# A change to a kernel

A Trainium2 kernel in raw Bass. Each change is traced through the code before it is run; then its result is given, and at the end why.

## The inputs

From the reference program:

~~~python
D_MODEL = 1024
BATCH = 1
SEQ = 256
DEPTH = 2
N_MIXERS = 2
N_CONV_LAYERS = (DEPTH + 1) // 2
N_ATTN_LAYERS = DEPTH // 2
D_FF = 2816
CONV_WIDTH = 3
HEAD_DIM = 64
N_HEADS = D_MODEL // HEAD_DIM
DILATION_GROUPS = ((128, 1), (512, 4), (2048, 16))
N_GROUPS = len(DILATION_GROUPS)
BLOCK = 128
N_BUCKETS = 32
MAX_EXACT = N_BUCKETS // 2
MAX_DISTANCE = 2048
RMS_EPS = 1e-6
NEG_INF = -1e30
DEPTH_2 = 1
RET_HEADS = 4
RET_DK = 128
RET_DV = D_MODEL // RET_HEADS
GDN_HEADS = 4
GDN_DK = 128
GDN_DV = D_MODEL // GDN_HEADS
CHUNK = 64
CONV_K = 4
N_GROUPS_2 = 4
EXPERTS_PER_GROUP = 4
TOP_K = 2
D_FF_EXPERT = 512
ROPE_BASE = 10000.0
NORM_EPS = 1e-6
L2_EPS = 1e-6
N_MOD = 6
RET_QK = RET_HEADS * RET_DK
RET_V = RET_HEADS * RET_DV
GDN_QK = GDN_HEADS * GDN_DK
GDN_V = GDN_HEADS * GDN_DV
IN_WIDTHS = (RET_QK, RET_QK, RET_V, RET_V, GDN_QK, GDN_QK, GDN_V, GDN_V, GDN_HEADS, GDN_HEADS, D_MODEL, D_MODEL)
D_IN = sum(IN_WIDTHS)
F32 = jnp.float32
_drawn_inputs = setup_inputs
def setup_inputs(seed=0):
    out = dict(first_inputs(seed))
    for name, value in second_inputs(seed + 1).items():
        if name != "x":
            out[name + "_2"] = value
    return out
def setup_inputs(seed=0):
    import zlib
    import numpy as np
    out = dict(_drawn_inputs(seed))
    spreads = {}
    factors = {'attn_q_gain': 7.848,
     'attn_k_gain': 7.566,
     'mod_b_2': 4.138,
     'norm_mix_w_2': 8.0,
     'gdn_a_log_2': 4.455,
     'gdn_dt_bias_2': 3.543,
     'gdn_norm_w_2': 8.0,
     'norm_ffn_w_2': 8.0,
     'b_group_2': 8.0,
     'b_router_2': 33.427}
    for name, (base, spread) in spreads.items():
        noise = np.random.default_rng([zlib.crc32(name.encode()), seed]).standard_normal(out[name].shape)
        drawn = base * np.exp(spread * noise) if base else spread * noise
        out[name] = jnp.asarray(drawn.astype(out[name].dtype))
    for name, factor in factors.items():
        out[name] = (out[name] * factor).astype(out[name].dtype)
    return out
~~~

## The kernel

This version passes the check below. Parts that the changes do not touch are left out, as marked.

~~~python
from contextlib import ExitStack
import numpy as np
import concourse.bass as bass
from concourse import mybir
F32 = mybir.dt.float32
F32R = mybir.dt.float32r
ALU = mybir.AluOpType
ACT = mybir.ActivationFunctionType
AX_X = mybir.AxisListType.X
P = 128
T = 256
TT = T // P
D = 1024
KT = D // P
D_FF = 2816
STEP_F = 256
N_FFN = D_FF // STEP_F
# ... lines 18 to 24 left out
RH, DK, DV = 4, 128, 256
# ... lines 26 to 28 left out
UNIT = 2048
STAGE, GATE_ROW_AT = 94576, 86384
RAW = 3
SPLIT = 3
U_FFN = 3 * N_FFN
U_CONV, U_ATT, U_MIX, U_OUT = 12, 36, 32, 4
U0 = {}
# ... lines 36 to 39 left out
    U0[_name] = _at
    _at += _n
COL = {}
# ... lines 43 to 45 left out
    COL[_name] = _at
# ... lines 47 to 49 left out
    COL[_name] = _at
    _at += _n
ROWS_B = _at - ROWS_A
N_COLS = _at
# ... lines 54 to 62 left out
def build(nc, a, out):
    with ExitStack() as ctx:
# ... lines 65 to 88 left out
        def S(name):
            name = COUNTER.get(name, name)
            if name not in sems:
                sems[name] = ctx.enter_context(nc.semaphore(name))
            return sems[name]
        def sb(name, shape, dt=F32, scope=ctx):
            return scope.enter_context(nc.sbuf_tensor(name, shape, dt))
        hi = [sb(f"hi{i}", [P, UNIT], F32R) for i in range(SPLIT)]
        lo = [sb(f"lo{i}", [P, UNIT], F32R) for i in range(SPLIT)]
        xT_hi = sb("xT_hi", [P, KT, T], F32R)
        xT_lo = sb("xT_lo", [P, KT, T], F32R)
# ... lines 100 to 104 left out
            hid0_hi, hid0_lo = sb("hid0_hi", [P, 4, T], F32R, sc), sb("hid0_lo", [P, 4, T], F32R, sc)
# ... lines 106 to 126 stand in the diff
        moe_rows = nc.dram_tensor("expert_rows", (2 * T, D), F32, kind="Internal")
        bias_vec = nc.dram_tensor("bias_by_distance", (ATT_G * HEADS, DIST), F32, kind="Internal")
        def ffn_memory(sc, tag):
            m = {}
            m["h_hi"] = [sb(f"{tag}_hhi{i}", [P, 2, T], F32R, sc) for i in range(2)]
            m["h_lo"] = [sb(f"{tag}_hlo{i}", [P, 2, T], F32R, sc) for i in range(2)]
            m["silu"] = [sb(f"{tag}_silu{i}", [P, 512], F32, sc) for i in range(2)]
# ... lines 134 to 141 stand in the diff
            bmask = sb("bmask", [ATT_G * HEADS, DIST], F32, sc)
            bvec = sb("bvec", [ATT_G * HEADS, DIST], F32, sc)
            mod_raw = [sb(f"modraw{i}", [P, 4, 512], F32, sc) for i in range(2)]
            mod_part = sb("modpart", [P, 512], F32, sc)
            mod_acc = sb("modacc", [P, 4, 512], F32, sc)
        with ExitStack() as sc:
            y_hi = sb("y_hi", [P, KT, T], F32R, sc)
            y_lo = sb("y_lo", [P, KT, T], F32R, sc)
# ... lines 150 to 173 left out
        with ExitStack() as sc:
            FM3 = ffn_memory(sc, "ffn3")
# ... lines 176 to 179 left out
        with ExitStack() as sc:
# ... lines 181 to 185 left out
            incl = sb("incl", [P, P], F32, sc)
# ... lines 187 to 198 stand in the diff
            dec = sb("dec", [P, TT, RH, P], F32, sc)
            amat = sb("amat", [P, TT, RH, P], F32, sc)
# ... lines 201 to 206 stand in the diff
            return x.rearrange("p (h d) -> p h d", h=RH)
# ... lines 208 to 225 left out
        with ExitStack() as sc:
# ... lines 227 to 250 left out
            order = sb("order", [P, 15], mybir.dt.int32, sc)
# ... lines 252 to 256 left out
        with ExitStack() as sc:
            sb("below_gate_row", [P, GATE_ROW_AT // 4], F32, sc)
            gate_row = sb("gate_row", [P, 2, D], F32, sc)
# ... lines 260 to 265 stand in the diff
            for dst, src in halves:
                sp.dma_start(dst, src).then_inc(S(f"raw_loaded{u % RAW}"), 16)
        done = set()
        def round_ahead(act, first, units=(0, 1)):
            for u in (first + i for i in units):
                round_unit(act, u)
                done.add(("a", u))
        def split_ahead(dve, first, units=(0, 1)):
            for u in (first + i for i in units):
                split_unit(dve, u)
                done.add(("s", u))
        def round_unit(act, u, it=None, per=0):
# ... lines 278 to 284 left out
        def split_unit(dve, u, it=None, per=0):
# ... lines 286 to 290 left out
        def pe_wait_unit(pe, u, it=None, per=0):
            pe.wait_ge(S("lo_ready"), u + 1 if it is None else it * per + (u + 1))
        def wait_used(eng, u, it=None, per=0):
            eng.wait_ge(S("pair_used"), u + 1 if it is None else it * per + (u + 1))
        def warm(n, bank):
            for _ in range(n):
                nc.tensor.matmul(ps[:, bank, 0:P], ones[:, :], ones[:, :], start=True, stop=True, skip_group_check=True)
        def product(dst, w_hi, w_lo, x_hi, x_lo, start, stop):
# ... lines 299 to 328 stand in the diff
            w_hi = hi[u % SPLIT][:, :].rearrange("p (k n) -> p k n", k=KT)
            w_lo = lo[u % SPLIT][:, :].rearrange("p (k n) -> p k n", k=KT)
            for k in range(KT):
                wait_pair(pe, turn, k)
                for f in range(2):
                    fs = slice(f * P, f * P + P)
                    last = product(ps[:, bank, f * T:f * T + T], w_hi[:, k, fs], w_lo[:, k, fs], xT_hi[:, k, :],
                                   xT_lo[:, k, :], k == 0 and f == 0, k == KT - 1)
            last.then_inc(S("pair_used"), 1)
# ... lines 338 to 352 stand in the diff
        def norm_dve(dve, n):
            for t in range(TT):
                dve.wait_ge(S("norm_rms"), 2 * n + t + 1)
# ... lines 356 to 362 stand in the diff
                for k in range(KT):
                    ins = nc.tensor.transpose(ps[:, TURN_BANK[n] + k // 2, (k % 2) * T + t * P:(k % 2) * T + t * P + P],
                                              src[:, t, k * P:k * P + P], ident[:, :])
                    if t == TT - 1:
                        ins.then_inc(S("turned"), 1)
        def turn_act(act, n, scale, shift):
            for k in range(KT):
                act.wait_ge(S("turned"), KT * n + 2 * (k // 2) + 2)
                src = ps[:, TURN_BANK[n] + k // 2, (k % 2) * T:(k % 2) * T + T]
                if scale is None:
                    ins = nc.scalar.activation(val[:, k, :], src, ACT.Copy)
                else:
                    ins = nc.scalar.activation(val[:, k, :], src, ACT.Identity, scale=scale[:, k:k + 1],
                                               bias=0.0 if shift is None else shift[:, k:k + 1])
                ins.then_inc(S("turned_val"), 1)
        def turn_dve(dve, n):
# ... lines 379 to 393 stand in the diff
                return self.u0 + (3 * j - 1 if j else 0)
            def out(self, j):
                return self.u0 + 3 * j + (4 if j < self.n - 1 else 2)
        PER = 6
# ... lines 398 to 403 left out
        def ffn_sp(sp, f, w_in, w_out, mod_src=None, mod_ring=None, mod_n=0):
# ... lines 405 to 422 left out
            def step(i, it):
# ... lines 424 to 427 left out
                if f.mod is not None and it is not None:
# ... lines 429 to 432 left out
                    for v in range(2):
                        sp.dma_start(mod_ring[b][:, :, v * 256:v * 256 + 256],
                                     src[:, :, bass.ds(it * 256 + vec[v] * D, 256)]).then_inc(S(f"mod_loaded{b}"), 16)
            ffn_loop(sp, f, step)
            load_out(f.n - 1, None)
        def ffn_act(act, f):
            m = f.mem
            def step(i, it):
# ... lines 441 to 464 stand in the diff
                dve.wait_ge(S(f"mod_loaded{b}"), it * 32 + (mod_n * 128 + 32))
                for k in range(4):
                    kk = 4 * b + k
                    src = mod_ring[b][:, k, :]
                    if k:
                        dve.wait_ge(S("mod_sum"), it * 6 + (mod_n * 24 + 3 * b + k))
# ... lines 471 to 474 left out
                    else:
                        dst = mod_part[:, :] if kk < KT - 1 else mod_acc[:, bass.ds(it, 1), :].rearrange("p a n -> p (a n)")
                        ins = nc.vector.scalar_tensor_tensor(dst, src, cs[:, kk:kk + 1], mod_part[:, :], ALU.mult, ALU.add)
                    ins.then_inc(S("mod_sum" if k < 3 else f"mod_free{b}"), 1)
            def step(i, it):
# ... lines 480 to 534 stand in the diff
            if t == 0:
# ... lines 536 to 572 stand in the diff
        def gates_pe(pe):
# ... lines 574 to 588 left out
        def add_gated(dve, last_unit, v, tmp, n, banks=ACC):
            dve.wait_ge(S("gate_row"), 4)
            for t in range(TT):
                wait_acc(dve, last_unit, t)
                for c in range(2):
# ... lines 594 to 600 stand in the diff
                load_unit(sp, u0 + m, halves_k(u0 + m, src[:, 2 * m:2 * m + 2, :], 2))
        def out_act(act, u0):
            for m in range(U_OUT):
                round_unit(act, u0 + m)
# ... lines 605 to 614 stand in the diff
            for i in range(4):
# ... lines 616 to 620 left out
        def conv_pe(pe, n):
# ... lines 622 to 625 left out
                    feat_unit(pe, U0["conv"] + 3 * i + part, CB[i][part], n if i == part == 0 else None)
# ... lines 627 to 633 stand in the diff
                if i:
                    act.wait_ge(S("conv_v"), i)
                nc.scalar.activation(c_sb[:, :, :].rearrange("p f t -> p (f t)"), ps[:, CB[i][1], :],
                                     ACT.Copy).then_inc(S("conv_c"), 1)
# ... lines 638 to 646 left out
        def conv_dve(dve):
# ... lines 648 to 679 left out
            for m in range(U_OUT):
# ... lines 681 to 688 stand in the diff
        LOG0, SUM_AT = 2, ATT_G * P
# ... lines 690 to 706 left out
        def bias_pe(pe):
            pe.wait_ge(S("bias_in"), 48)
            pe.wait_ge(S("cols_copied"), 2)
            nc.tensor.matmul(ps[0:ATT_G * HEADS, 2, 0:DIST], relb[:, :], onehot[:, :], start=True, stop=True).then_inc(S("bias_mm"), 1)
        def bias_dve(dve):
            dve.wait_ge(S("bias_mm"), 1)
            dve.wait_ge(S("bias_in"), 48)
            nc.vector.tensor_tensor(bvec[:, :], ps[0:ATT_G * HEADS, 2, 0:DIST], bmask[:, :], ALU.add).then_inc(S("bias_masked"), 1)
# ... lines 715 to 723 left out
        def att_pe(pe, n):
# ... lines 725 to 799 left out
# ... lines 800 to 817 stand in the diff
                        act.wait_ge(S("qk_ss"), q)
                    nc.scalar.activation(sqr[:, :, :], stage[q % 2][:, :, :], ACT.Square).then_inc(S("qk_sq"), 1)
                    act.wait_ge(S("qk_ss"), q + 1)
                    nc.scalar.activation(hrms[:, :], hss[:, :], ACT.Sqrt, bias=eps[:, 0:1], scale=1.0 / DH).then_inc(S("qk_rms"), 1)
# ... lines 822 to 847 left out
        def att_dve(dve, n):
# ... lines 849 to 920 left out
# ... lines 921 to 928 stand in the diff
            return sm[:, i, 0:n]
# ... lines 930 to 942 left out
        def mix_sp(sp):
# ... lines 944 to 947 left out
            for c, (_, col) in enumerate(CHUNKS):
                for half in range(2):
                    u = U0["mix"] + 8 + 2 * c + half
# ... lines 951 to 957 stand in the diff
            pool.dma_start(wab[:, :, :], a["w_in"].rearrange("o (k p) n -> p (o k) n", p=P)[:, :, GA:GA + 8]).then_inc(S("wab_in"), 16)
# ... lines 959 to 1468 left out
                    nc.vector.tensor_tensor(wab_lo[:, :, :], wab[:, :, :], wab_hi[:, :, :].bitcast(F32), ALU.subtract).then_inc(S("wab_lo"), 1)
# ... lines 1470 to 1477 left out
            def gate(c):
                kind = CHUNKS[c][0]
                half = int(kind[2])
                dst = (gg if kind[:2] == "gb" else gr)[:, :, half * 512:half * 512 + 512]
                dve.wait_ge(S("proj_copy"), 2 * c + 2)
                nc.vector.tensor_tensor(dst, dst, sig[:, :, :], ALU.mult).then_inc(S("sig_used"), 1)
# ... lines 1484 to 1728 left out
        BLOCKS, GUU, DNU, N_BLOCKS = {}, {}, {}, 0
# ... lines 1730 to 1778 left out
        def router_pool(pool):
            for dst, src in ((rw[:, :, 0:4], a["w_group"].rearrange("o (k p) n -> p (o k) n", p=P)),
# ... lines 1781 to 1784 left out
                pool.dma_start(dst, src).then_inc(S("router_const"), 16)
        def zero_pool(pool):
            nc.gpsimd.memset(zero[:, :], 0.0).then_inc(S("zero_set"), 1)
            pool.wait_ge(S("zero_set"), 1)
# ... lines 1789 to 1795 stand in the diff
# ... lines 1796 to 1875 left out
            def inner_hi(b):
                act.wait_ge(S("e_turned"), b + 1)
                nc.scalar.activation(inner(e_hi, hid0_hi, b), ps[:, 6, :].rearrange("p (k s) -> p k s", k=4), ACT.Copy).then_inc(S("e_hi"), 1)
# ... lines 1879 to 1973 left out
                then(nc.vector.tensor_reduce(R2("sm", 4)[:, t, :], epick[:, t, :, :].rearrange("p g e -> p e g"), AX_X, ALU.add))
# ... lines 1975 to 2044 left out
            def inner_lo(b):
                dve.wait_ge(S("e_hi"), b + 1)
                nc.vector.tensor_tensor(inner(e_lo, hid0_lo, b), ps[:, 6, :].rearrange("p (k s) -> p k s", k=4),
                                        inner(e_hi, hid0_hi, b).bitcast(F32), ALU.subtract).then_inc(S("e_lo"), 1)
# ... lines 2049 to 2322 left out
        def _(pool):
# ... lines 2324 to 2329 left out
            mix_pool(pool)
# ... lines 2331 to 2361 stand in the diff
            act.wait_ge(S("mod_scale"), 2)
# ... lines 2363 to 2368 left out
            moe_act(act)
# ... lines 2370 to 2387 stand in the diff
            norm_dve(dve, 1)
# ... lines 2389 to 2410 stand in the diff
            add_to_h(dve, F3.out(N_FFN - 1), 0.5)
# ... lines 2412 to 2429 left out
        def _(pe):
# ... lines 2431 to 2433 left out
            nc.tensor.transpose(ps[:, 2, 0:ROWS_A], rows_a[0:ROWS_A, :], ident[0:ROWS_A, 0:ROWS_A]).then_inc(S("tables_turned"), 1)
# ... lines 2435 to 2456 stand in the diff
            turn_norm(7, 8)
# ... lines 2458 to 2473 left out
    half = DK // 2
# ... lines 2475 to 2518 left out
~~~

## The check

Each version is built for the chip and then run in the instruction-level simulator with its race detector on. The run must end, and the outputs must be finite and agree with the reference within bounds. A version can fail by a data race, a semaphore race, a deadlock, NaN or inf, wrong values, a read of memory that it has not written, or a refusal by the build. The simulator fills memory that was never written with NaN and refuses most reads of bytes that still belong to an earlier tile.

## Change 1, to the kernel above

~~~diff
--- before.py
+++ after.py
@@ -106,21 +106,6 @@
         sb("w16_home", [P, 2 * TT * D])
         xn = w16[:, 0:TT * D].rearrange("p (t d) -> p t d", t=TT)
         val = w16[:, TT * D:2 * TT * D].rearrange("p (k t) -> p k t", k=KT)
-        cols = sb("cols", [P, N_COLS])
-        ident = sb("ident", [P, P])
-        ones = sb("ones", [P, P])
-        mirror = sb("mirror", [P, P])
-        eps = sb("eps", [P, 1])
-        root = sb("root", [P, 1])
-        ssq = sb("ssq", [P, TT])
-        rms = sb("rms", [P, TT])
-        rstd = sb("rstd", [P, TT])
-        modcol = sb("modcol", [P, 4, KT])
-        cs = sb("cs", [P, KT])
-        rw = sb("rw", [P, KT, 20])
-        rb = sb("rb", [P, 20])
-        io4 = sb("io4", [P, 4])
-        amix = sb("amix", [P, 2, KT])
         ps = ctx.enter_context(nc.psum_tensor("ps", [P, 8, 512], F32))
         GU = [(0, 1), (2, 3)]
         ACC = [4, 5, 6, 7]
@@ -134,8 +119,8 @@
             m["prod"] = [sb(f"{tag}_prod{i}", [P, 512], F32, sc) for i in range(2)]
             return m
         with ExitStack() as sc:
+            FM = ffn_memory(sc, "ffn")
             rows_a, rows_b = sb("rows_a", [P, P], F32, sc), sb("rows_b", [P, P], F32, sc)
-            FM = ffn_memory(sc, "ffn")
             zero = sb("zero", [P, D], F32, sc)
             onehot = sb("onehot", [BUCKETS, DIST], F32, sc)
             relb = sb("relb", [BUCKETS, ATT_G * HEADS], F32, sc)
@@ -187,12 +172,8 @@
             lev1 = sb("lev1", [P, P], F32, sc)
             levT = sb("levT", [P, LEVELS, P], F32, sc)
             gnw = sb("gnw", [P, DV], F32, sc)
-            sm = sb("sm", [P, 40, 8], F32, sc)
-            wab = sb("wab", [P, KT, 8], F32, sc)
             sig = sb("sig", [P, TT, 512], F32, sc)
             gab = sig[0:8, 0, 0:T]
-            wab_hi = sb("wab_hi", [P, KT, 8], F32R, sc)
-            wab_lo = sb("wab_lo", [P, KT, 8], F32R, sc)
             cossin = sb("cossin", [P, 2, TT, 64], F32, sc)
             dtab = sb("dtab", [P, RH, T], F32, sc)
             ldB = sb("ldB", [P, TT, RH, P], F32, sc)
@@ -201,6 +182,10 @@
             amatT = sb("amatT", [P, TT, RH, P], F32, sc)
             inv_all = sb("inv", [P, 2 * TT * RH * P], F32, sc)
             late = sb("late", [P, 2048], F32, sc)
+            sm = sb("sm", [P, 40, 8], F32, sc)
+            wab = sb("wab", [P, KT, 8], F32, sc)
+            wab_hi = sb("wab_hi", [P, KT, 8], F32R, sc)
+            wab_lo = sb("wab_lo", [P, KT, 8], F32R, sc)
         def sq4(x):
             return x.rearrange("p (t h n) -> p t h n", t=TT, h=RH)
         def by_head(x):
@@ -260,6 +245,21 @@
         sb("stage_home", [P, STAGE // 4])
         raw = [sb(f"raw{i}", [P, UNIT]) for i in range(RAW)]
         h = sb("h", [P, TT, D])
+        ident = sb("ident", [P, P])
+        ones = sb("ones", [P, P])
+        mirror = sb("mirror", [P, P])
+        rw = sb("rw", [P, KT, 20])
+        cols = sb("cols", [P, N_COLS])
+        eps = sb("eps", [P, 1])
+        root = sb("root", [P, 1])
+        ssq = sb("ssq", [P, TT])
+        rms = sb("rms", [P, TT])
+        rstd = sb("rstd", [P, TT])
+        modcol = sb("modcol", [P, 4, KT])
+        cs = sb("cs", [P, KT])
+        rb = sb("rb", [P, 20])
+        io4 = sb("io4", [P, 4])
+        amix = sb("amix", [P, 2, KT])
         def load_unit(sp, u, halves, it=None, per=0):
             if u >= RAW:
                 sp.wait_ge(S("lo_ready"), u - RAW + 1 if it is None else it * per + (u - RAW + 1))
@@ -299,30 +299,39 @@
             nc.tensor.matmul(dst, w_hi, x_hi, start=start, stop=False, skip_group_check=True)
             nc.tensor.matmul(dst, w_hi, x_lo, start=False, stop=False, skip_group_check=True)
             return nc.tensor.matmul(dst, w_lo, x_hi, start=False, stop=stop, skip_group_check=True)
-        def out_unit(pe, u, o_hi, o_lo, k0, first, last, it=None, per=0):
+        def out_unit(pe, u, o_hi, o_lo, k0, first, last, it=None, per=0, between=None):
             pe_wait_unit(pe, u, it, per)
             w_hi = hi[u % SPLIT][:, :].rearrange("p (k n) -> p k n", k=2)
             w_lo = lo[u % SPLIT][:, :].rearrange("p (k n) -> p k n", k=2)
             order = [(k, t) for t in range(TT) for k in range(2)] if last else [(k, t) for k in range(2) for t in range(TT)]
-            for k, t in order:
+            for step, (k, t) in enumerate(order):
                 for n in range(2):
+                    if between and (step, n) in between:
+                        between[step, n]()
                     ts, ns = slice(t * P, t * P + P), slice(n * 512, n * 512 + 512)
                     last_mm = product(ps[:, ACC[2 * t + n], :], o_hi[:, k0 + k, ts], o_lo[:, k0 + k, ts],
                                       w_hi[:, k, ns], w_lo[:, k, ns], first and k == 0, last and k == 1)
                 if last and (k, t) == (1, 0):
                     last_mm.then_inc(S("acc_tile0"), 1)
             last_mm.then_inc(S("pair_used"), 1)
-        def tok_unit(pe, u, half, banks, turn=None):
-            pe_wait_unit(pe, u)
+        def tok_unit(pe, u, half, banks, fresh=None, it=None, per=0):
+            pe_wait_unit(pe, u, it, per)
             w_hi = hi[u % SPLIT][:, :].rearrange("p (k n) -> p k n", k=4)
             w_lo = lo[u % SPLIT][:, :].rearrange("p (k n) -> p k n", k=4)
-            for k in range(4):
-                kk = 4 * half + k
-                wait_pair(pe, turn, kk)
-                for t in range(TT):
-                    ts = slice(t * P, t * P + P)
-                    last = product(ps[:, banks[t], :], xT_hi[:, kk, ts], xT_lo[:, kk, ts], w_hi[:, k, :],
-                                   w_lo[:, k, :], kk == 0, kk == KT - 1)
+            by_tile = fresh is not None
+            for t, k in [(t, k) for t in range(TT) for k in range(4)] if by_tile else [(t, k) for k in range(4) for t in range(TT)]:
+                kk, ts = 4 * half + k, slice(t * P, t * P + P)
+                if by_tile and k % 2 == 0:
+                    wait_tile_pair(pe, fresh, t, kk // 2)
+                last = product(ps[:, banks[t], :], xT_hi[:, kk, ts], xT_lo[:, kk, ts], w_hi[:, k, :],
+                               w_lo[:, k, :], kk == 0, kk == KT - 1)
+                if by_tile and half == 0 and fresh:
+                    if (t, k) == (0, 1):
+                        turn_tile(pe, fresh, 1, 0)
+                    if (t, k) == (1, 0):
+                        turn_tile(pe, fresh, 0, 1)
+                    if (t, k) == (1, 1):
+                        turn_tile(pe, fresh, 1, 1)
             last.then_inc(S("pair_used"), 1)
         def feat_unit(pe, u, bank, turn=None):
             pe_wait_unit(pe, u)
@@ -338,15 +347,23 @@
         def halves_k(u, src, nk):
             dst = raw[u % RAW][:, :].rearrange("p (k n) -> p k n", k=nk)
             return [(dst[:, 0:nk // 2, :], src[:, 0:nk // 2, :]), (dst[:, nk // 2:nk, :], src[:, nk // 2:nk, :])]
-        def norm_act(act, n):
-            if n == 0:
-                act.wait_ge(S("eps_set"), 1)
-            nc.scalar.activation(root[:, :], eps[:, :], ACT.Sqrt)
+        TURN_OF = {0: 0, 2: 2, 3: 3, 4: 4, 5: 6}
+        N_TURNS = 9
+        TURNED_BY_TILE = [i in TURN_OF.values() for i in range(N_TURNS)]
+        XT_AT = [sum(8 if TURNED_BY_TILE[j] else 4 for j in range(i)) for i in range(N_TURNS)]
+        XT_HI_AT = [sum(0 if TURNED_BY_TILE[j] else 4 for j in range(i)) for i in range(N_TURNS)]
+        X_AT = {1: 0, 6: 2, 7: 4}
+        def norm_sums_act(act, n):
             for t in range(TT):
                 if n:
-                    act.wait_ge(S("h_ready"), 2 * n - 1 + t)
+                    act.wait_ge(S("h_ready"), 4 * (n - 1) + 2 * t + 2)
                 else:
                     act.wait_ge(S(f"x_loaded{t}"), 16)
+                nc.scalar.activation(xn[:, t, :], h[:, t, :], ACT.Square, accum_out=ssq[:, t:t + 1]).then_inc(S("norm_sq"), 1)
+        def norm_act(act, n):
+            nc.scalar.activation(root[:, :], eps[:, :], ACT.Sqrt)
+            for t in range(TT):
+                act.wait_ge(S("h_ready"), 4 * (n - 1) + 2 * t + 2)
                 nc.scalar.activation(xn[:, t, :], h[:, t, :], ACT.Square, accum_out=ssq[:, t:t + 1]).then_inc(S("norm_sq"), 1)
                 act.wait_ge(S("norm_sq"), 2 * n + t + 1)
                 nc.scalar.activation(rms[:, t:t + 1], ssq[:, t:t + 1], ACT.Sqrt, bias=eps[:, 0:1], scale=1.0 / D).then_inc(S("norm_rms"), 1)
@@ -356,7 +373,65 @@
                 nc.vector.reciprocal(rstd[:, t:t + 1], rms[:, t:t + 1]).then_inc(S("norm_rstd"), 1)
                 dve.wait_ge(S("norm_rstd"), 2 * n + t + 1)
                 nc.vector.tensor_scalar(xn[:, t, :], h[:, t, :], rstd[:, t:t + 1], None, ALU.mult).then_inc(S("norm_x"), 1)
-        TURN_BANK = {n: 0 if n in (5, 7) else 4 for n in range(9)}
+        TILE_BANKS = {n: (4, 6, 4, 6) if n == 0 else (2, 4, 6, 2) for n in TURN_OF}
+        TILE_PARTS = [(half, t) for half in range(2) for t in range(TT)]
+        def tile_block(n, i, j):
+            return ps[:, TILE_BANKS[n][i] + j // 2, (j % 2) * P:(j % 2) * P + P]
+        def turn_tile(pe, n, t, half):
+            i = TILE_PARTS.index((half, t))
+            if n:
+                pe.wait_ge(S("h_ready"), 4 * (n - 1) + (4 if half else 2 * t + 1))
+            else:
+                pe.wait_ge(S(f"x_loaded{t}"), 16)
+            if i == 3 or n == 0 and i == 2:
+                pe.wait_ge(S("xT_ready"), XT_AT[TURN_OF[n]] + (4 if n == 0 and i == 3 else 2))
+            for j in range(4):
+                c = (4 * half + j) * P
+                ins = nc.tensor.transpose(tile_block(n, i, j), h[:, t, c:c + P], ident[:, :])
+                if j % 2:
+                    ins.then_inc(S("turned"), 1)
+        def tiles_act(act, n, gain):
+            for i, (half, t) in enumerate(TILE_PARTS):
+                ts = slice(t * P, t * P + P)
+                for pair in range(2):
+                    act.wait_ge(S("turned"), KT * TURN_OF[n] + 2 * i + pair + 1)
+                    for j in (2 * pair, 2 * pair + 1):
+                        k = 4 * half + j
+                        ins = nc.scalar.activation(xT_hi[:, k, ts], tile_block(n, i, j), ACT.Identity,
+                                                   scale=gain[:, k:k + 1], bias=0.0)
+                    ins.then_inc(S("turned_val"), 1)
+            if n == 0:
+                act.wait_ge(S("eps_set"), 1)
+            norm_sums_act(act, n)
+            act.wait_ge(S("norm_sq"), 2 * n + 2)
+            nc.scalar.activation(rms[:, :], ssq[:, :], ACT.Sqrt, bias=eps[:, 0:1], scale=1.0 / D).then_inc(S("norm_rms"), 2)
+        def tile_dve(dve, n, half, t, gain):
+            i, ts = TILE_PARTS.index((half, t)), slice(t * P, t * P + P)
+            for pair in range(2):
+                dve.wait_ge(S("turned_val"), KT * TURN_OF[n] + 2 * i + pair + 1)
+                for j in (2 * pair, 2 * pair + 1):
+                    k = 4 * half + j
+                    ins = nc.vector.scalar_tensor_tensor(xT_lo[:, k, ts], tile_block(n, i, j), gain[:, k:k + 1],
+                                                         xT_hi[:, k, ts].bitcast(F32), ALU.mult, ALU.subtract)
+                ins.then_inc(S("xT_ready"), 1)
+        def rstd_dve(dve, n):
+            dve.wait_ge(S("norm_rms"), 2 * n + 2)
+            nc.vector.reciprocal(rstd[:, :], rms[:, :]).then_inc(S("norm_rstd"), 2)
+        def add_and_turn_dve(dve, n, last_unit, factor, gain, next_unit):
+            split_ahead(dve, next_unit, (0,))
+            add_tile(dve, last_unit, factor, 0)
+            tile_dve(dve, n, 0, 0, gain)
+            add_tile(dve, last_unit, factor, 1)
+            tile_dve(dve, n, 0, 1, gain)
+            split_ahead(dve, next_unit, (1,))
+            tile_dve(dve, n, 1, 0, gain)
+            tile_dve(dve, n, 1, 1, gain)
+            rstd_dve(dve, n)
+        def wait_tile_pair(pe, n, t, pair):
+            pe.wait_ge(S("xT_ready"), XT_AT[TURN_OF[n]] + 4 * (pair // 2) + 2 * t + pair % 2 + 1)
+        def turn_ahead(pe, n):
+            return {(3, 0): lambda: turn_tile(pe, n, 0, 0)}
+        TURN_BANK = {n: 0 if n in (5, 7) else 4 for n in (1, 5, 7, 8)}
         def turn_pe(pe, n, src, ready, counts):
             for t in range(TT):
                 pe.wait_ge(S(ready), AT.get(ready, 0) + counts[t])
@@ -379,15 +454,15 @@
             for k in range(0, KT, 2):
                 dve.wait_ge(S("turned_val"), KT * n + k + 2)
                 nc.vector.tensor_copy(xT_hi[:, k:k + 2, :], val[:, k:k + 2, :]).then_inc(S("xT_hi_ready"), 1)
-                dve.wait_ge(S("xT_hi_ready"), KT // 2 * n + k // 2 + 1)
+                dve.wait_ge(S("xT_hi_ready"), XT_HI_AT[n] + k // 2 + 1)
                 nc.vector.tensor_tensor(xT_lo[:, k:k + 2, :], val[:, k:k + 2, :], xT_hi[:, k:k + 2, :].bitcast(F32),
                                         ALU.subtract).then_inc(S("xT_ready"), 1)
         def wait_pair(pe, n, k):
             if n is not None and k % 2 == 0:
-                pe.wait_ge(S("xT_ready"), KT // 2 * n + k // 2 + 1)
+                pe.wait_ge(S("xT_ready"), XT_AT[n] + k // 2 + 1)
         class Ffn:
-            def __init__(self, u0, base, n, mem, mod=None):
-                self.u0, self.base, self.n, self.mem, self.mod = u0, base, n, mem, mod
+            def __init__(self, u0, base, n, mem, norm, mod=None):
+                self.u0, self.base, self.n, self.mem, self.norm, self.mod = u0, base, n, mem, norm, mod
                 self.peel = 3 if n % 2 else 2
                 self.loops = (n - self.peel) // 2
             def ab(self, j):
@@ -441,24 +516,29 @@
                 round_unit(act, f.ab(i), it, PER)
                 round_unit(act, f.ab(i) + 1, it, PER)
                 if i:
-                    hidden(i - 1, it)
+                    gate(i - 1, it)
                     round_unit(act, f.out(i - 1), it, PER)
-            def hidden(j, it):
+                    inner_hi(i - 1, it)
+            def gate(j, it):
                 b = j % 2
-                J = f.base + j
                 wait_used(act, f.ab(j) + 1, it, PER)
-                if J >= 2:
-                    act.wait_ge(S("prod_ready"), J - 1 if it is None else it * 2 + (J - 1))
-                nc.scalar.activation(m["silu"][b][:, :], ps[:, GU[b][0], :], ACT.Silu).then_inc(S("silu_ready"), 1)
-                act.wait_ge(S("prod_ready"), J + 1 if it is None else it * 2 + (J + 1))
+                if j == 0:
+                    act.wait_ge(S("norm_rstd"), 2 * f.norm + 2)
+                for t in range(TT):
+                    nc.scalar.activation(m["silu"][b][:, t * 256:t * 256 + 256], ps[:, GU[b][t], 0:256], ACT.Silu,
+                                         scale=rstd[:, t:t + 1]).then_inc(S("silu_ready"), 1)
+            def inner_hi(j, it):
+                b, J = j % 2, f.base + j
+                act.wait_ge(S("hid_turned"), J + 1 if it is None else it * 2 + (J + 1))
                 if j >= 2:
                     wait_used(act, f.out(j - 2), it, PER)
-                nc.scalar.activation(m["h_hi"][b][:, :, :].rearrange("p k t -> p (k t)"), m["prod"][b][:, :],
+                nc.scalar.activation(m["h_hi"][b][:, :, :].rearrange("p k t -> p (k t)"), ps[:, GU[b][0], :],
                                      ACT.Copy).then_inc(S("hid_hi"), 1)
             ffn_loop(act, f, step)
-            hidden(f.n - 1, None)
+            gate(f.n - 1, None)
             round_unit(act, f.out(f.n - 1))
-        def ffn_dve(dve, f, mod_ring=None, mod_part=None, mod_acc=None, mod_n=0):
+            inner_hi(f.n - 1, None)
+        def ffn_dve(dve, f, mod_ring=None, mod_part=None, mod_acc=None, mod_n=0, after_first=None):
             m = f.mem
             def modulation(i, it):
                 b = i - f.peel
@@ -480,55 +560,61 @@
                 split_unit(dve, f.ab(i), it, PER)
                 split_unit(dve, f.ab(i) + 1, it, PER)
                 if i:
-                    hidden(i - 1, it)
+                    up(i - 1, it)
                     split_unit(dve, f.out(i - 1), it, PER)
+                    inner_lo(i - 1, it)
                 if f.mod is not None and it is not None:
                     modulation(i, it)
-            def hidden(j, it):
-                b = j % 2
-                J = f.base + j
-                dve.wait_ge(S("silu_ready"), J + 1 if it is None else it * 2 + (J + 1))
-                if J >= 2:
-                    dve.wait_ge(S("hid_lo"), J - 1 if it is None else it * 2 + (J - 1))
-                nc.vector.tensor_tensor(m["prod"][b][:, :], m["silu"][b][:, :], ps[:, GU[b][1], :], ALU.mult).then_inc(S("prod_ready"), 1)
+                if i == 0 and after_first:
+                    after_first(dve)
+            def up(j, it):
+                b, J = j % 2, f.base + j
+                if j == 0:
+                    dve.wait_ge(S("norm_rstd"), 2 * f.norm + 2)
+                for t in range(TT):
+                    c, done = slice(t * 256, t * 256 + 256), 2 * J + t + 1
+                    dve.wait_ge(S("silu_ready"), done if it is None else it * 4 + done)
+                    ins = nc.vector.scalar_tensor_tensor(m["prod"][b][:, c], ps[:, GU[b][t], 256:512], rstd[:, t:t + 1], m["silu"][b][:, c],
+                                                         ALU.mult, ALU.mult)
+                ins.then_inc(S("prod_ready"), 1)
+            def inner_lo(j, it):
+                b, J = j % 2, f.base + j
                 dve.wait_ge(S("hid_hi"), J + 1 if it is None else it * 2 + (J + 1))
                 if j >= 2:
                     wait_used(dve, f.out(j - 2), it, PER)
-                nc.vector.tensor_tensor(m["h_lo"][b][:, :, :].rearrange("p k t -> p (k t)"), m["prod"][b][:, :],
+                nc.vector.tensor_tensor(m["h_lo"][b][:, :, :].rearrange("p k t -> p (k t)"), ps[:, GU[b][0], :],
                                         m["h_hi"][b][:, :, :].rearrange("p k t -> p (k t)").bitcast(F32),
                                         ALU.subtract).then_inc(S("hid_lo"), 1)
             ffn_loop(dve, f, step)
-            hidden(f.n - 1, None)
+            up(f.n - 1, None)
             split_unit(dve, f.out(f.n - 1))
-        def ffn_pe(pe, f, turn=None):
+            inner_lo(f.n - 1, None)
+        def ffn_pe(pe, f, then=None, after_first=None):
             m = f.mem
             def step(i, it):
-                b = i % 2
                 if i >= 2:
-                    J = f.base + i
-                    pe.wait_ge(S("prod_ready"), J - 1 if it is None else it * 2 + (J - 1))
+                    output(i - 2, it)
                 for half in range(2):
-                    u = f.ab(i) + half
-                    pe_wait_unit(pe, u, it, PER)
-                    w_hi = hi[u % SPLIT][:, :].rearrange("p (k n) -> p k n", k=4)
-                    w_lo = lo[u % SPLIT][:, :].rearrange("p (k n) -> p k n", k=4)
-                    for k in range(4):
-                        kk = 4 * half + k
-                        wait_pair(pe, turn if i == 0 else None, kk)
-                        for g in range(2):
-                            for ft in range(2):
-                                cs_ = slice(g * 256 + ft * P, g * 256 + ft * P + P)
-                                last = product(ps[:, GU[b][g], ft * T:ft * T + T], w_hi[:, k, cs_], w_lo[:, k, cs_],
-                                               xT_hi[:, kk, :], xT_lo[:, kk, :], kk == 0 and ft == 0, kk == KT - 1)
-                    last.then_inc(S("pair_used"), 1)
-                if i:
-                    output(i - 1, it)
-            def output(j, it):
+                    tok_unit(pe, f.ab(i) + half, half, GU[i % 2], f.norm if i == 0 else None, it, PER)
+                    if i and half == 0:
+                        inner_turn(i - 1, it)
+                if i == 0 and after_first:
+                    after_first(pe)
+            def inner_turn(j, it):
+                b, J = j % 2, f.base + j
+                pe.wait_ge(S("prod_ready"), J + 1 if it is None else it * 2 + (J + 1))
+                for k in range(2):
+                    for t in range(TT):
+                        c = t * 256 + k * P
+                        last = nc.tensor.transpose(ps[:, GU[b][0], k * T + t * P:k * T + t * P + P], m["prod"][b][:, c:c + P], ident[:, :])
+                last.then_inc(S("hid_turned"), 1)
+            def output(j, it, between=None):
                 J = f.base + j
                 pe.wait_ge(S("hid_lo"), J + 1 if it is None else it * 2 + (J + 1))
-                out_unit(pe, f.out(j), m["h_hi"][j % 2], m["h_lo"][j % 2], 0, j == 0 and it is None, j == f.n - 1, it, PER)
+                out_unit(pe, f.out(j), m["h_hi"][j % 2], m["h_lo"][j % 2], 0, j == 0, j == f.n - 1, it, PER, between)
             ffn_loop(pe, f, step)
-            output(f.n - 1, None)
+            output(f.n - 2, None, {(2, 0): lambda: inner_turn(f.n - 1, None)})
+            output(f.n - 1, None, then)
         LAST_OUT = [U0["ffn0"] + U_FFN - 1, U0["conv_out"] + U_OUT - 1, U0["ffn1"] + U_FFN - 1, U0["ffn2"] + U_FFN - 1,
                     U0["att_out"] + U_OUT - 1, U0["ffn3"] + U_FFN - 1, U0["mix_out"] + U_OUT - 1, U0["moe"] + 3 * N_MOE - 1]
         def wait_acc(eng, last_unit, t):
@@ -536,37 +622,41 @@
                 eng.wait_ge(S("acc_tile0"), LAST_OUT.index(last_unit) + 1)
             else:
                 wait_used(eng, last_unit)
+        def add_tile(dve, last_unit, factor, t):
+            wait_acc(dve, last_unit, t)
+            for n in range(2):
+                hs = h[:, t, n * 512:n * 512 + 512]
+                nc.vector.scalar_tensor_tensor(hs, ps[:, ACC[2 * t + n], :], factor, hs, ALU.mult, ALU.add).then_inc(S("h_ready"), 1)
         def add_to_h(dve, last_unit, factor):
             for t in range(TT):
-                wait_acc(dve, last_unit, t)
-                for n in range(2):
-                    hs = h[:, t, n * 512:n * 512 + 512]
-                    ins = nc.vector.scalar_tensor_tensor(hs, ps[:, ACC[2 * t + n], :], factor, hs, ALU.mult, ALU.add)
-                ins.then_inc(S("h_ready"), 1)
-        F0 = Ffn(U0["ffn0"], 0, N_FFN, FM, mod=0)
-        F1 = Ffn(U0["ffn1"], N_FFN, N_FFN, FM, mod=1)
-        F2 = Ffn(U0["ffn2"], 2 * N_FFN, N_FFN, FM)
-        F3 = Ffn(U0["ffn3"], 3 * N_FFN, N_FFN, FM3, mod=3)
+                add_tile(dve, last_unit, factor, t)
+        F0 = Ffn(U0["ffn0"], 0, N_FFN, FM, 0, mod=0)
+        F1 = Ffn(U0["ffn1"], N_FFN, N_FFN, FM, 2, mod=1)
+        F2 = Ffn(U0["ffn2"], 2 * N_FFN, N_FFN, FM, 3)
+        F3 = Ffn(U0["ffn3"], 3 * N_FFN, N_FFN, FM3, 5, mod=3)
+        MOD_BANK = (3, 7)
         def mod_cols_pe(pe, n):
             pe.wait_ge(S("mod_free1"), 4 * (n + 1))
+            if n:
+                pe.wait_ge(S("h_ready"), 12)
             for v in range(2):
                 for k in range(KT):
                     c = v * 256 + (k % 2) * P
-                    last = nc.tensor.matmul(ps[:, 3, v * KT + k:v * KT + k + 1], mod_acc[:, k // 2, c:c + P], ones[:, 0:1],
+                    last = nc.tensor.matmul(ps[:, MOD_BANK[n], v * KT + k:v * KT + k + 1], mod_acc[:, k // 2, c:c + P], ones[:, 0:1],
                                             start=(v == 0 and k == 0), stop=True, skip_group_check=True)
             last.then_inc(S("mod_turned"), 1)
         def mod_cols_dve(dve, n):
             dve.wait_ge(S("mod_turned"), n + 1)
             for v in range(2):
                 b = COL["modb"] + MOD_PAIR[n][v] * KT
-                nc.vector.tensor_tensor(modcol[:, 2 * n + v, :], ps[:, 3, v * KT:v * KT + KT], cols[:, b:b + KT],
+                nc.vector.tensor_tensor(modcol[:, 2 * n + v, :], ps[:, MOD_BANK[n], v * KT:v * KT + KT], cols[:, b:b + KT],
                                         ALU.add).then_inc(S("mod_cols"), 1)
             dve.wait_ge(S("mod_cols"), 2 * n + 2)
             b = COL[("nmix2", "nffn2")[n]]
             nc.vector.scalar_tensor_tensor(amix[:, n, :], modcol[:, 2 * n + 1, :], 1.0, cols[:, b:b + KT], ALU.add,
                                            ALU.mult).then_inc(S("mod_scale"), 1)
         def gates_sp(sp):
-            sp.wait_ge(S("h_ready"), 10)
+            sp.wait_ge(S("h_ready"), 20)
             for v in range(2):
                 vec = MOD_PAIR[3][v]
                 sp.dma_start(modb_row[:, v, :], a["mod_b"][:, vec * D:vec * D + D]).then_inc(S("gate_bias"), 16)
@@ -594,7 +684,7 @@
                     nc.vector.tensor_tensor(tmp[:, t, c * 512:c * 512 + 512], ps[:, banks[2 * t + c], :],
                                             gate_row[:, v, c * 512:c * 512 + 512], ALU.mult).then_inc(S("gated"), 1)
                 dve.wait_ge(S("gated"), 4 * n + 2 * t + 2)
-                nc.vector.tensor_tensor(h[:, t, :], h[:, t, :], tmp[:, t, :], ALU.add).then_inc(S("h_ready"), 1)
+                nc.vector.tensor_tensor(h[:, t, :], h[:, t, :], tmp[:, t, :], ALU.add).then_inc(S("h_ready"), 2)
         def out_sp(sp, u0, w):
             src = w.rearrange("(k p) n -> p k n", p=P)
             for m in range(U_OUT):
@@ -605,10 +695,10 @@
         def out_dve(dve, u0):
             for m in range(U_OUT):
                 split_unit(dve, u0 + m)
-        def out_pe(pe, u0, o_hi, o_lo, turn=None):
+        def out_pe(pe, u0, o_hi, o_lo, turn, then):
             for m in range(U_OUT):
                 wait_pair(pe, turn, 2 * m)
-                out_unit(pe, u0 + m, o_hi, o_lo, 2 * m, m == 0, m == U_OUT - 1)
+                out_unit(pe, u0 + m, o_hi, o_lo, 2 * m, m == 0, m == U_OUT - 1, between=then if m == U_OUT - 1 else None)
         CB = [(0, 1, 2), (3, 4, 5), (6, 7, 0), (1, 2, 3)]
         def conv_sp(sp):
             src = a["conv_w_in"].rearrange("o (k p) n -> p (o k) n", p=P)
@@ -627,7 +717,8 @@
             pe.wait_ge(S("conv_y"), 3)
             for m in range(U_OUT):
                 pe.wait_ge(S("conv_lo"), m + 1)
-                out_unit(pe, U0["conv_out"] + m, y_hi, y_lo, 2 * m, m == 0, m == U_OUT - 1)
+                out_unit(pe, U0["conv_out"] + m, y_hi, y_lo, 2 * m, m == 0, m == U_OUT - 1,
+                         between=turn_ahead(pe, 2) if m == U_OUT - 1 else None)
         def conv_act(act):
             def copy(i):
                 wait_used(act, U0["conv"] + 3 * i + 1)
@@ -681,8 +772,7 @@
                 split_unit(dve, U0["conv_out"] + m)
                 if m == 1:
                     mix(3)
-            split_ahead(dve, U0["ffn1"])
-            add_to_h(dve, U0["conv_out"] + 3, 1.0)
+            add_and_turn_dve(dve, 2, U0["conv_out"] + 3, 1.0, cols[:, COL["ffn2"]:COL["ffn2"] + KT], U0["ffn1"])
         NCH = 6 * ATT_G
         def is_qk(ch):
             return ch % 6 < 4
@@ -800,18 +890,20 @@
             warm(BRIDGE_TURN, 3)
             turn_pe(pe, n + 1, att_o, "att_half", (2, 2))
             warm(BRIDGE_TURN, 7)
-            out_pe(pe, U0["att_out"], xT_hi, xT_lo, n + 1)
+            out_pe(pe, U0["att_out"], xT_hi, xT_lo, n + 1, turn_ahead(pe, 5))
         def att_act(act, n):
             def post(ch):
                 u = U0["att"] + 2 * ch
                 wait_used(act, u + 1)
                 g, c = ch // 6, ch % 6
                 q = qk_index(ch)
+                if ch == 0:
+                    act.wait_ge(S("norm_rstd"), 2 * n + 2)
                 if is_qk(ch) and q >= 2:
                     act.wait_ge(S("qk_norm"), q - 1)
                 for t in range(TT):
                     dst = stage[q % 2][:, t, :] if is_qk(ch) else vt[:, g, t, (c - 4) * 512:(c - 4) * 512 + 512]
-                    nc.scalar.activation(dst, ps[:, 2 * (ch % 2) + t, :], ACT.Copy).then_inc(S("qkv_copy"), 1)
+                    nc.scalar.activation(dst, ps[:, 2 * (ch % 2) + t, :], ACT.Identity, scale=rstd[:, t:t + 1], bias=0.0).then_inc(S("qkv_copy"), 1)
                 if is_qk(ch):
                     act.wait_ge(S("qkv_copy"), 2 * ch + 2)
                     if q:
@@ -921,8 +1013,7 @@
             half_out(1)
             turn_dve(dve, n + 1)
             out_dve(dve, U0["att_out"])
-            split_ahead(dve, U0["ffn3"])
-            add_to_h(dve, U0["att_out"] + 3, 1.0)
+            add_and_turn_dve(dve, 5, U0["att_out"] + 3, 1.0, cols[:, COL["ffn2"] + KT:COL["ffn2"] + 2 * KT], U0["ffn3"])
         (RSS, RRMS, RRSTD, QSS0, QSS1, QRMS0, QRMS1, QRSTD0, QRSTD1, BETA, ALOG, DTB, EA, GX, GABS, GEXP, DEN, REC, SFR,
          SQ, POLY, LNP, RELU, SP_, LD, GC, GL, EGC, GLD, EGL, BG, OSS, ORMS, ORSTD) = range(34)
         def row(i, n=8):
@@ -951,7 +1042,7 @@
                     load_unit(sp, u, halves_k(u, src[:, 4 * half:4 * half + 4, col:col + 512], 4))
             out_sp(sp, U0["mix_out"], a["w_out"].rearrange("o k n -> (o k) n"))
         def mix_pool(pool):
-            pool.wait_ge(S("h_ready"), 12)
+            pool.wait_ge(S("h_ready"), 24)
             for i in range(2):
                 nc.gpsimd.memset(xpad[i][:, :, 0:GDN_TAPS - 1], 0.0).then_inc(S("gd_pad"), 1)
             pool.wait_ge(S("gate_sum"), 1)
@@ -1789,7 +1880,7 @@
             for i in range(2 * TT):
                 pool.dma_start(moe_rows.ap()[i * P:i * P + P, :], zero[:, :]).then_inc(S("rows_zeroed"), 16)
         def moe_pool(pool):
-            pool.wait_ge(S("h_ready"), 14)
+            pool.wait_ge(S("h_ready"), 28)
             for dst, src in ((strict[:, :], a["strict"]), (slot_no[:, :], a["slot_no"]), (moe_cols[:, :], a["moe_cols"])):
                 pool.dma_start(dst, src).then_inc(S("moe_const"), 16)
             pool.dma_start(now[:, :], a["norm_out_w"].rearrange("(o n) -> o n", o=1).to_broadcast([P, D])).then_inc(S("now_loaded"), 16)
@@ -2331,31 +2422,25 @@
             moe_pool(pool)
         @block.scalar
         def _(act):
-            norm_act(act, 0)
             act.wait_ge(S("cols_ready"), 2)
+            tiles_act(act, 0, cols[:, COL["ffn1"]:COL["ffn1"] + KT])
             nc.scalar.activation(cs[:, :], cols[:, COL["c"]:COL["c"] + KT], ACT.Silu).then_inc(S("cs_ready"), 1)
-            turn_act(act, 0, cols[:, COL["ffn1"]:COL["ffn1"] + KT], None)
-            round_ahead(act, U0["ffn0"])
             ffn_act(act, F0)
             round_ahead(act, U0["conv"])
             norm_act(act, 1)
             turn_act(act, 1, cols[:, COL["mix"]:COL["mix"] + KT], None)
             conv_act(act)
             round_ahead(act, U0["ffn1"])
-            norm_act(act, 2)
-            turn_act(act, 2, cols[:, COL["ffn2"]:COL["ffn2"] + KT], None)
+            tiles_act(act, 2, cols[:, COL["ffn2"]:COL["ffn2"] + KT])
             ffn_act(act, F1)
             round_ahead(act, U0["ffn2"])
-            norm_act(act, 3)
-            turn_act(act, 3, cols[:, COL["ffn1"] + KT:COL["ffn1"] + 2 * KT], None)
+            tiles_act(act, 3, cols[:, COL["ffn1"] + KT:COL["ffn1"] + 2 * KT])
             ffn_act(act, F2)
             round_ahead(act, U0["att"])
-            norm_act(act, 4)
-            turn_act(act, 4, cols[:, COL["mix"] + KT:COL["mix"] + 2 * KT], None)
+            tiles_act(act, 4, cols[:, COL["mix"] + KT:COL["mix"] + 2 * KT])
             att_act(act, 4)
             round_ahead(act, U0["ffn3"])
-            norm_act(act, 5)
-            turn_act(act, 6, cols[:, COL["ffn2"] + KT:COL["ffn2"] + 2 * KT], None)
+            tiles_act(act, 5, cols[:, COL["ffn2"] + KT:COL["ffn2"] + 2 * KT])
             ffn_act(act, F3)
             round_ahead(act, U0["mix"])
             norm_act(act, 6)
@@ -2370,18 +2455,19 @@
             norm_act(act, 8)
         @block.vector
         def _(dve):
-            norm_dve(dve, 0)
             dve.wait_ge(S("tables_turned"), 2)
             nc.vector.tensor_copy(cols[:, 0:ROWS_A], ps[:, 2, 0:ROWS_A]).then_inc(S("cols_copied"), 1)
             nc.vector.tensor_copy(cols[:, ROWS_A:N_COLS], ps[:, 3, 0:ROWS_B]).then_inc(S("cols_copied"), 1)
             dve.wait_ge(S("cols_copied"), 2)
             g = cols[:, COL["qgain"]:COL["qgain"] + ATT_G]
             nc.vector.tensor_scalar(g, g, DH ** -0.5, None, ALU.mult).then_inc(S("cols_ready"), 2)
-            turn_dve(dve, 0)
+            dve.wait_ge(S("cols_ready"), 2)
+            for half, t in TILE_PARTS:
+                tile_dve(dve, 0, half, t, cols[:, COL["ffn1"]:COL["ffn1"] + KT])
+            bias_dve(dve)
             split_ahead(dve, U0["ffn0"])
-            bias_dve(dve)
+            rstd_dve(dve, 0)
             dve.wait_ge(S("cs_ready"), 1)
-            dve.wait_ge(S("cols_ready"), 2)
             ffn_dve(dve, F0, mod_raw, mod_part, mod_acc, 0)
             split_ahead(dve, U0["conv"])
             add_to_h(dve, F0.out(N_FFN - 1), 0.5)
@@ -2389,22 +2475,11 @@
             turn_dve(dve, 1)
             mod_cols_dve(dve, 0)
             conv_dve(dve)
-            norm_dve(dve, 2)
-            turn_dve(dve, 2)
             ffn_dve(dve, F1, mod_raw, mod_part, mod_acc, 1)
-            split_ahead(dve, U0["ffn2"])
-            add_to_h(dve, F1.out(N_FFN - 1), 0.5)
-            norm_dve(dve, 3)
-            turn_dve(dve, 3)
-            mod_cols_dve(dve, 1)
-            ffn_dve(dve, F2)
-            split_ahead(dve, U0["att"])
-            add_to_h(dve, F2.out(N_FFN - 1), 0.5)
-            norm_dve(dve, 4)
-            turn_dve(dve, 4)
+            add_and_turn_dve(dve, 3, F1.out(N_FFN - 1), 0.5, cols[:, COL["ffn1"] + KT:COL["ffn1"] + 2 * KT], U0["ffn2"])
+            ffn_dve(dve, F2, after_first=lambda eng: mod_cols_dve(eng, 1))
+            add_and_turn_dve(dve, 4, F2.out(N_FFN - 1), 0.5, cols[:, COL["mix"] + KT:COL["mix"] + 2 * KT], U0["att"])
             att_dve(dve, 4)
-            norm_dve(dve, 5)
-            turn_dve(dve, 6)
             ffn_dve(dve, F3, mod_raw3, mod_part3, mod_acc3, 2)
             gates_dve(dve)
             split_ahead(dve, U0["mix"])
@@ -2435,22 +2510,20 @@
             nc.tensor.transpose(ps[:, 3, 0:ROWS_B], rows_b[0:ROWS_B, :], ident[0:ROWS_B, 0:ROWS_B]).then_inc(S("tables_turned"), 1)
             def turn_norm(n, k, then=lambda: warm(BRIDGE_TURN, 3), bridge=BRIDGE_NORM):
                 warm(bridge, 3)
-                turn_pe(pe, k, xn, "norm_x", (2 * n + 1, 2 * n + 2))
+                turn_pe(pe, k, xn, "norm_x", (X_AT[n] + 1, X_AT[n] + 2))
                 then()
-            turn_norm(0, 0, bridge=0, then=lambda: bias_pe(pe))
-            ffn_pe(pe, F0, 0)
+            for half, t in TILE_PARTS:
+                turn_tile(pe, 0, t, half)
+            bias_pe(pe)
+            ffn_pe(pe, F0)
             pe.wait_ge(S("bias_out"), 16)
             pe.wait_ge(S("rows_zeroed"), 64)
             turn_norm(1, 1, then=lambda: mod_cols_pe(pe, 0))
             conv_pe(pe, 1)
-            turn_norm(2, 2)
-            ffn_pe(pe, F1, 2)
-            turn_norm(3, 3, then=lambda: mod_cols_pe(pe, 1))
-            ffn_pe(pe, F2, 3)
-            turn_norm(4, 4)
+            ffn_pe(pe, F1, turn_ahead(pe, 3))
+            ffn_pe(pe, F2, turn_ahead(pe, 4), after_first=lambda eng: mod_cols_pe(eng, 1))
             att_pe(pe, 4)
-            turn_norm(5, 6)
-            ffn_pe(pe, F3, 6)
+            ffn_pe(pe, F3)
             turn_norm(6, 7, then=lambda: warm(BRIDGE_TURN, 7))
             mix_proj_pe(pe, 7)
             mix_out_pe(pe)
~~~

### Trace

1. Diff in order.
- Small persistent tensors (`cols`, `ident`, … `amix`) move from before `ps` to after `h`.
- `rows_a/rows_b` move behind `FM`; `sm`, `wab*` move to the end of their scope.
- `out_unit` gains `between`; `tok_unit` gains `fresh`, `it`, `per`.
- Norms 0, 2, 3, 4, 5 stop building `xn`. Raw `h` is transposed by tile (`turn_tile`, `tiles_act`, `tile_dve`) and `rstd` is applied after the product.
- `turned`, `turned_val`, `xT_ready`, `xT_hi_ready`, `norm_x`, `h_ready` are renumbered.
- The FFN becomes token-major: `gate`, `up`, `inner_turn`, `inner_hi`, `inner_lo`, new semaphore `hid_turned`. PE output lags by two steps.
- `mod_cols` 1 moves into F2 and bank 7.
- `post` scales by `rstd`; the block bodies are reordered.

2. Space and names. Each moved tensor keeps its shape, so the persistent total and each scope's total are unchanged. `cols` and `ident` are now created later, and the printed uses sit in functions called from the blocks. The new aliases concern, among others, `rows_a`, `wab` and `sm`. `rows_a` is read by the first transposes only. `wab` is filled after `h_ready` 24 and `gate_sum`, when F3 has finished. No new overlap in time is printed.

3. Turn counts. `TURN_OF.values()` is {0,2,3,4,6}, so `XT_AT` = 0,8,12,20,28,36,40,48,52 and `XT_HI_AT` is 0, 4, 8, 12 at turns 1, 5, 7, 8. `tile_dve` increments `xT_ready` twice for each of four parts, 8; `turn_dve` gives 4. `turned` gets 2 × 4 = 8 per tiled turn and `turned_val` also 8, so `KT*n` still fits turns 1, 5, 7, 8. `norm_x` comes only from norms 1, 6, 7 before their turns, matching `X_AT` 0, 2, 4. These agree.

4. `h_ready`. `add_tile` gives 2 per tile; `add_gated` gives `then_inc(…, 2)`; 4 per phase. Norm n waits `4*(n-1)+2*t+2`. The fixed waits become 20, 24, 28, double the old. Does the MoE phase also give 4? Norm 8 needs 30 and 32; `add_gated` has `n` and `banks` parameters, but its MoE call is in left-out lines.

5. Start of the kernel. PE parts for n=0 use banks 4-5, 6-7, 4-5, 6-7. Part 2 waits `xT_ready` 2 and part 3 waits 4, so each reused pair has been read by ACT and DVE. DVE waits `tables_turned` and `cols_ready`, then runs `tile_dve`; ACT waits `cols_ready`. `bias_pe` into bank 2 follows `cols_copied`. The removed `round_ahead(act, U0["ffn0"])` leaves units 0 and 1 to `ffn_act` step 0; DVE's `split_ahead` waits on those, and ACT reaches them without needing the split. `eps_set` is still awaited before the Sqrt. No cycle.

6. Turn between phases, n=2. In the last output unit the order is (0,0),(1,0),(0,1),(1,1). `acc_tile0` fires after (1,0); before step 3 PE waits `h_ready` 5. DVE has split next unit 0 (slot freed by an earlier unit), and adds tile 0, so 5 arrives. Part 0 goes to banks 2-3. Can conv still be reading those? `CB[3]` = (1,2,3), and `mix(3)` runs at m=1, before DVE's splits of units 2 and 3; unit 3 waits its `lo_ready`, in DVE order after them. After an FFN, banks 2-3 held j=9, whose last reader is `inner_lo(9)`; output(9) waited `hid_lo`.

7. The remaining parts are issued in `tok_unit` of the next phase, half 0. After (t=0,k=1), part 1 waits `+3`: banks 4-5 were read by tile 0's adds. After (1,0), part 2 waits `+4`: banks 6-7 read. After (1,1), part 3 reuses 2-3 behind `XT_AT+2`. For t=1,k=0, PE waits `XT_AT+3`, produced by `tile_dve(0,1)` from part 1, already issued. DVE splits unit 1 between parts 1 and 2, and half 1 needs that. No circular wait. Each pair owns one bank, so ACT reads the first while PE writes the second, and DVE follows `turned_val`; the Trainium skill's PSUM page makes bank × quadrant the unit of collision, and no bank here has two engines at once.

8. Does overwriting xT hurt? In attention, `out_pe` uses xT as operand. Part 0 writes k=0..3 of tile 0, while the last unit reads k=6,7. Parts 1 to 3 are issued after that unit; matmuls complete in program order, as the skill's TensorE page states. Closed by the `turned` waits.

9. FFN indices, n=11, peel 3, four loop trips. Units: ab(0)=0,1; ab(1)=2,3; out(0)=4; ab(2)=5,6; out(1)=7; … out(8)=28; ab(10)=29,30; out(9)=31; out(10)=32. PE consumes step 2 as output(0)=4, then 5,6: increasing order, so the `pair_used` counts hold. In the loop i=3,4 give output(1),(2) with `it`; `j == 0` occurs only in the peel. `silu_ready` is 2 per j, 4 per trip: `it*4+2J+t+1` is right.

10. Progress in step 1: ACT rounds 2, 3, gate(0), round 4, inner_hi(0), which waits `hid_turned`. PE does unit 2, then inner_turn(0) waiting `prod_ready`; DVE splits 2, 3 and runs up(0). It advances. Step 2: round 7 needs unit 4 used, that is output(0), whose `hid_lo` needs only DVE step 1. Tail: output(9) pauses at (2,0) for inner_turn(10); `prod_ready` comes from up(10), after gate(10), which needs unit 30 used, already done. DVE then splits 32 and runs inner_lo(10). It ends.

11. FFN hazards and layout. PSUM bank t holds gate 0:256 and up 256:512, as each unit carries both. `prod` is tokens by t*256+f, and the transpose lands at k*T+t*P, matching `h_hi` [2,T]. Bank GU[b][0] is rewritten after `prod_ready`; tok_unit of step j+2 follows output(j), hence `hid_lo`. `prod[b]` is rewritten by up(j+2) after PE's pair_used of step j+2, later than inner_turn(j). `h_hi` waits out(j-2). All are ordered. `scalar_tensor_tensor` has one PSUM input; its `rstd` is awaited by `norm_rstd` in `up` and `gate`.

12. `mod_cols` 1. Bank 7 held part 2 of turn 3; F2's half 1 waited `XT_AT+8`, so it is read. `h_ready` 12 covers the ACC adds. `output(0)` overwrites bank 7 after `hid_lo`, which DVE issues after `mod_cols_dve` waited on `mod_cols`. This bank is closed too.

13. `tok_unit`'s last argument is now an index into `TURN_OF`. Attention's 4 is present; 7 is not. If the mix chunks passed 7, the build would stop with a KeyError. `mix_proj_pe` is left out; its first 8 units lie outside the chunks, and `feat_unit`, which keeps `turn`, could cover them.

14. Values. RMS scaling per token commutes with the product. Attention scales every copied chunk by `rstd[:, t]`, tokens on partitions; SiLU gets `scale=rstd`, and `up` multiplies by it. The gains go in through `tiles_act` and `tile_dve` by feature. `xT_lo` is ps·gain − hi. Finite and equal up to rounding.

15. No fault stands on the printed lines. The riskiest access is part 3 rewriting banks 2-3, closed by `pe.wait_ge(S("xT_ready"), XT_AT[TURN_OF[n]] + …2)`. What remains is in unseen lines: old counts of `xT_ready`, `norm_x` or `h_ready`, and mix's call of `tok_unit`. The forecast is a pass.

Verdict before the run: it passes the check (chance of passing: 77 in 100).

### Result

The version passed the check. It also gave the right result on a Trainium2 chip.

## Why change 1 passed

A near version failed with a data race:

~~~text
PsumBankConflict: PSUM bank conflict (core 0): Activation READ(ps) and the earlier PE WRITE(ps) both use PSUM bank 4, partitions 0-31, and nothing orders them: the earlier instruction is PE instruction #18 and engine Activation is only synchronized with PE instructions through #16.
Prior Instruction I-6205 :  PE Matmult out=[dt.float32@ps_set+2432:[[4096, 128], [1, 128]]] in=[dt.float32@ident_set:[[128, 128], [1, 128]], dt.float32@h_set+384:[[2048, 128], [1, 128]]] start_tensor_calc=True stop_tensor_calc=True is_transpose=True tile_size=(128, 128) tile_position=(0, 0)  update:S[turned]++1
[cut]
~~~

From that version to this one (the hunks that bear on the fault; one other is left out):

~~~diff
--- before.py
+++ after.py
@@ -374,14 +374,19 @@
                 dve.wait_ge(S("norm_rstd"), 2 * n + t + 1)
                 nc.vector.tensor_scalar(xn[:, t, :], h[:, t, :], rstd[:, t:t + 1], None, ALU.mult).then_inc(S("norm_x"), 1)
-        TILE_BANK = {n: (4, 6) if n == 0 else (2, 4) for n in TURN_OF}
+        TILE_BANKS = {n: (4, 6, 4, 6) if n == 0 else (2, 4, 6, 2) for n in TURN_OF}
         TILE_PARTS = [(half, t) for half in range(2) for t in range(TT)]
+        def tile_block(n, i, j):
+            return ps[:, TILE_BANKS[n][i] + j // 2, (j % 2) * P:(j % 2) * P + P]
         def turn_tile(pe, n, t, half):
+            i = TILE_PARTS.index((half, t))
             if n:
-                pe.wait_ge(S("h_ready"), 4 * (n - 1) + 2 * t + half + 1)
+                pe.wait_ge(S("h_ready"), 4 * (n - 1) + (4 if half else 2 * t + 1))
             else:
                 pe.wait_ge(S(f"x_loaded{t}"), 16)
+            if i == 3 or n == 0 and i == 2:
+                pe.wait_ge(S("xT_ready"), XT_AT[TURN_OF[n]] + (4 if n == 0 and i == 3 else 2))
             for j in range(4):
                 c = (4 * half + j) * P
-                ins = nc.tensor.transpose(ps[:, TILE_BANK[n][t] + half, j * P:j * P + P], h[:, t, c:c + P], ident[:, :])
+                ins = nc.tensor.transpose(tile_block(n, i, j), h[:, t, c:c + P], ident[:, :])
                 if j % 2:
                     ins.then_inc(S("turned"), 1)
@@ -393,5 +398,5 @@
                     for j in (2 * pair, 2 * pair + 1):
                         k = 4 * half + j
-                        ins = nc.scalar.activation(xT_hi[:, k, ts], ps[:, TILE_BANK[n][t] + half, j * P:j * P + P], ACT.Identity,
+                        ins = nc.scalar.activation(xT_hi[:, k, ts], tile_block(n, i, j), ACT.Identity,
                                                    scale=gain[:, k:k + 1], bias=0.0)
                     ins.then_inc(S("turned_val"), 1)
@@ -407,5 +412,5 @@
                 for j in (2 * pair, 2 * pair + 1):
                     k = 4 * half + j
-                    ins = nc.vector.scalar_tensor_tensor(xT_lo[:, k, ts], ps[:, TILE_BANK[n][t] + half, j * P:j * P + P], gain[:, k:k + 1],
+                    ins = nc.vector.scalar_tensor_tensor(xT_lo[:, k, ts], tile_block(n, i, j), gain[:, k:k + 1],
                                                          xT_hi[:, k, ts].bitcast(F32), ALU.mult, ALU.subtract)
                 ins.then_inc(S("xT_ready"), 1)
~~~

The riskiest access is the raw-`h` transpose by tile: PE writes PSUM while Activation and DVE read earlier blocks. It holds because `tile_block` gives each pair of blocks a bank of its own, `TILE_BANKS[n][i] + j // 2`, and `turned` is raised once per pair. Activation's wait for `2 * i + pair + 1` therefore covers every write PE has made to that bank for this part.

In the near version the bank was `TILE_BANK[n][t] + half`, so all four blocks of a part shared one bank. After the first pair's increment Activation could read while PE still wrote the second pair. The message shows this: bank 4, PE instruction #18 a transpose of `h`, Activation synchronized only through #16. Its input offset 384 is block j=3, and its output offset 2432 is column 384 of bank 4, so it belongs to the second pair of the first part; that Activation's read is the first pair's is likely.

Spreading a part over two banks makes later parts reuse banks. The new wait `if i == 3 or n == 0 and i == 2:` on `xT_ready` holds PE until DVE has read them. The rule, one bank and quadrant never touched by two unordered engines, stands in the skill's PSUM page and in the message.

The trace in hindsight. The forecast was right. Step 7 decided it: "Each pair owns one bank, so ACT reads the first while PE writes the second" is exactly what the near version lacked, and steps 5, 6 and 7 close the reuse of banks 4 to 7 and 2-3.

The count in step 6, "before step 3 PE waits `h_ready` 5", stands: for n=2 it is 4*(2-1)+1 = 5. Recounted, `XT_AT`, `XT_HI_AT`, `X_AT` and the unit order of step 9 also stand. Step 13 misnames one thing: the key into `TURN_OF` is `fresh`, the fifth argument of `tok_unit`, while the last is `per`; its point about 4 and 7 stands. 

Steps 4 and 13 rested on left-out lines (the MoE call of `add_gated`, `mix_proj_pe`). The pass settles both doubts: norm 8's waits were met and no lookup in `TURN_OF` failed.

To carry over. When one engine signals part of a PSUM write and another starts reading on that signal, check that the writes still to come lie in another bank, and that each later reuse of a bank waits for its last reader.
